# Layer 0 post-mixer norm: sum of squares folded and split for a float32r matmul, with the lambda arithmetic moved into the output projection

A Trainium2 kernel in raw Bass, reviewed for correctness before it was run.

## The reference

~~~python
import math
import jax, jax.numpy as jnp
from jax import lax
import numpy as np
D_MODEL = 1024
BATCH = 1
SEQ = 512
DEPTH = 2
CHUNK = 64
N_META = 16
N_MIXERS = 2
D_FF = 4 * D_MODEL
EPS = 1e-6
M_HEADS = 8
M_DQK = D_MODEL // (2 * M_HEADS)
M_DV = D_MODEL // M_HEADS
M_QK = M_HEADS * M_DQK
M_V = M_HEADS * M_DV
M_IN = 2 * M_QK + 2 * M_V + 2 * M_HEADS
M_CHUNK = 64
A_HEADS = 8
A_DH = D_MODEL // (2 * A_HEADS)
A_DV = 2 * A_DH
Q_BLOCK = 128
SUBLN_EPS = 1e-5
N_MLSTM = (DEPTH + 1) // 2
N_DIFF = DEPTH // 2
kernel_name = "hybrid_mlstm_diffattn_stream_encoder"
def rmsnorm(x, g, eps=EPS):
    xf = x.astype(jnp.float32)
    y = xf * lax.rsqrt(jnp.mean(xf * xf, axis=-1, keepdims=True) + eps)
    return (y * g.astype(jnp.float32)).astype(x.dtype)
def chunk_end(p):
    if p < N_META:
        return N_META
    return N_META + ((p - N_META) // CHUNK + 1) * CHUNK
def mlstm_mixer(h, w_in, b_gate, head_gain, w_out):
    B, L, _ = h.shape
    f32 = jnp.float32
    proj = (h @ w_in).astype(f32)
    q, k, v, o, gates = jnp.split(proj, [M_QK, 2 * M_QK, 2 * M_QK + M_V, 2 * M_QK + 2 * M_V], axis=-1)
    gates = gates + b_gate.astype(f32)
    ig, fg = gates[..., :M_HEADS], gates[..., M_HEADS:]
    pad = (-L) % M_CHUNK
    Lp = L + pad
    nc = Lp // M_CHUNK
    def to_chunks(t, d):
        t = jnp.pad(t, ((0, 0), (0, pad), (0, 0)))
        return t.reshape(B, nc, M_CHUNK, M_HEADS, d).transpose(0, 3, 1, 2, 4)
    def gate_chunks(g):
        g = jnp.pad(g, ((0, 0), (0, pad), (0, 0)))
        return g.reshape(B, nc, M_CHUNK, M_HEADS).transpose(0, 3, 1, 2)
    qc = to_chunks(q, M_DQK) * (M_DQK ** -0.5)
    kc = to_chunks(k, M_DQK)
    vc = to_chunks(v, M_DV)
    igc = gate_chunks(ig)
    lfc = gate_chunks(jax.nn.log_sigmoid(fg))
    b = jnp.cumsum(lfc, axis=-1)
    b_end = b[..., -1]
    a = b_end[..., None] - b + igc
    def step(carry, inp):
        C, n, m = carry
        k_s, v_s, a_s, be = inp
        m_new = jnp.maximum(be + m, jnp.max(a_s, axis=-1))
        decay = jnp.exp(be + m - m_new)
        w = jnp.exp(a_s - m_new[..., None])
        C_new = decay[..., None, None] * C + jnp.einsum('bhs,bhsd,bhse->bhde', w, k_s, v_s)
        n_new = decay[..., None] * n + jnp.einsum('bhs,bhsd->bhd', w, k_s)
        return (C_new, n_new, m_new), (C, n, m)
    init = (jnp.zeros((B, M_HEADS, M_DQK, M_DV), f32),
            jnp.zeros((B, M_HEADS, M_DQK), f32),
            jnp.zeros((B, M_HEADS), f32))
    xs = (kc.transpose(2, 0, 1, 3, 4), vc.transpose(2, 0, 1, 3, 4),
          a.transpose(2, 0, 1, 3), b_end.transpose(2, 0, 1))
    _, (C_prev, n_prev, m_prev) = lax.scan(step, init, xs)
    C_prev = C_prev.transpose(1, 2, 0, 3, 4)
    n_prev = n_prev.transpose(1, 2, 0, 3)
    m_prev = m_prev.transpose(1, 2, 0)
    causal = np.tril(np.ones((M_CHUNK, M_CHUNK), dtype=bool))
    log_d = jnp.where(causal, b[..., :, None] - b[..., None, :] + igc[..., None, :], -jnp.inf)
    m_inter = b + m_prev[..., None]
    m_t = jnp.maximum(m_inter, jnp.max(log_d, axis=-1))
    d_mat = jnp.exp(log_d - m_t[..., None])
    s = jnp.einsum('bhctd,bhcsd->bhcts', qc, kc) * d_mat
    inter = jnp.exp(m_inter - m_t)
    num = (inter[..., None] * jnp.einsum('bhctd,bhcde->bhcte', qc, C_prev)
           + jnp.einsum('bhcts,bhcse->bhcte', s, vc))
    den = inter * jnp.einsum('bhctd,bhcd->bhct', qc, n_prev) + jnp.sum(s, axis=-1)
    hh = num / jnp.maximum(jnp.abs(den), jnp.exp(-m_t))[..., None]
    hh = hh.transpose(0, 2, 3, 1, 4).reshape(B, Lp, M_HEADS, M_DV)[:, :L]
    hh = hh * lax.rsqrt(jnp.mean(hh * hh, axis=-1, keepdims=True) + EPS)
    hh = hh * head_gain.astype(f32).reshape(M_HEADS, M_DV)
    out = (jax.nn.sigmoid(o) * hh.reshape(B, L, M_V)).astype(h.dtype)
    return out @ w_out
def diff_attention(h, w_in, lam_vecs, head_gain, w_out, layer_idx):
    B, L, _ = h.shape
    f32 = jnp.float32
    lambda_init = 0.8 - 0.6 * math.exp(-0.3 * layer_idx)
    proj = h @ w_in
    q, k, v = jnp.split(proj, 3, axis=-1)
    q = (q.astype(f32) * (A_DH ** -0.5)).reshape(B, L, A_HEADS, 2, A_DH)
    k = k.astype(f32).reshape(B, L, A_HEADS, 2, A_DH)
    v = v.astype(f32).reshape(B, L, A_HEADS, A_DV)
    lv = lam_vecs.astype(f32)
    lam = jnp.exp(jnp.sum(lv[0] * lv[1])) - jnp.exp(jnp.sum(lv[2] * lv[3])) + lambda_init
    pos = np.arange(L)
    cid = np.where(pos < N_META, 0, 1 + (pos - N_META) // CHUNK)
    outs = []
    for s0 in range(0, L, Q_BLOCK):
        e0 = min(s0 + Q_BLOCK, L)
        ke = min(L, chunk_end(e0 - 1))
        mask = cid[None, :ke] <= cid[s0:e0, None]
        sc = jnp.einsum('bqhcd,bkhcd->bhcqk', q[:, s0:e0], k[:, :ke])
        p = jax.nn.softmax(jnp.where(mask, sc, -jnp.inf), axis=-1)
        attn = p[:, :, 0] - lam * p[:, :, 1]
        outs.append(jnp.einsum('bhqk,bkhe->bqhe', attn, v[:, :ke]))
    o = jnp.concatenate(outs, axis=1)
    o = o * lax.rsqrt(jnp.mean(o * o, axis=-1, keepdims=True) + SUBLN_EPS)
    o = o * head_gain.astype(f32).reshape(A_HEADS, A_DV) * (1.0 - lambda_init)
    return o.reshape(B, L, A_HEADS * A_DV).astype(h.dtype) @ w_out
def sq_relu_mlp(y, w_up, w_down):
    u = y @ w_up
    return jnp.square(jax.nn.relu(u)) @ w_down
def setup_inputs(seed: int = 0) -> dict:
    key = jax.random.key(seed)
    ks = jax.random.split(key, 16)
    nrm = jax.random.normal
    f32 = jnp.float32
    x = nrm(ks[0], (BATCH, SEQ, D_MODEL), f32)
    meta_tokens = nrm(ks[1], (N_META, D_MODEL), f32)
    norm_gains = 1.0 + 0.02 * nrm(ks[2], (DEPTH, 2, D_MODEL), f32)
    mlstm_w_in = nrm(ks[3], (N_MLSTM, D_MODEL, M_IN), f32) * D_MODEL ** -0.5
    ig_bias = 0.1 * nrm(ks[4], (N_MLSTM, M_HEADS), f32)
    fg_bias = jnp.linspace(3.0, 6.0, M_HEADS, dtype=f32)[None, :] + 0.1 * nrm(ks[5], (N_MLSTM, M_HEADS), f32)
    mlstm_b_gate = jnp.concatenate([ig_bias, fg_bias], axis=-1)
    mlstm_head_gain = 1.0 + 0.02 * nrm(ks[6], (N_MLSTM, M_V), f32)
    mlstm_w_out = nrm(ks[7], (N_MLSTM, M_V, D_MODEL), f32) * M_V ** -0.5
    diff_w_in = nrm(ks[8], (N_DIFF, D_MODEL, 3 * D_MODEL), f32) * D_MODEL ** -0.5
    diff_lambda = 0.1 * nrm(ks[9], (N_DIFF, 4, A_DH), f32)
    diff_head_gain = 1.0 + 0.02 * nrm(ks[10], (N_DIFF, A_HEADS * A_DV), f32)
    diff_w_out = nrm(ks[11], (N_DIFF, A_HEADS * A_DV, D_MODEL), f32) * (A_HEADS * A_DV) ** -0.5
    mlp_w_up = nrm(ks[12], (DEPTH, D_MODEL, D_FF), f32) * D_MODEL ** -0.5
    mlp_w_down = nrm(ks[13], (DEPTH, D_FF, D_MODEL), f32) * D_FF ** -0.5
    final_gain = 1.0 + 0.02 * nrm(ks[14], (D_MODEL,), f32)
    return {"x": x, "meta_tokens": meta_tokens, "norm_gains": norm_gains,
            "mlstm_w_in": mlstm_w_in, "mlstm_b_gate": mlstm_b_gate,
            "mlstm_head_gain": mlstm_head_gain, "mlstm_w_out": mlstm_w_out,
            "diff_w_in": diff_w_in, "diff_lambda": diff_lambda,
            "diff_head_gain": diff_head_gain, "diff_w_out": diff_w_out,
            "mlp_w_up": mlp_w_up, "mlp_w_down": mlp_w_down, "final_gain": final_gain}
def reference(x, meta_tokens, norm_gains, mlstm_w_in, mlstm_b_gate, mlstm_head_gain, mlstm_w_out,
              diff_w_in, diff_lambda, diff_head_gain, diff_w_out, mlp_w_up, mlp_w_down, final_gain):
    B = x.shape[0]
    meta = jnp.broadcast_to(meta_tokens.astype(x.dtype)[None], (B, N_META, D_MODEL))
    h = jnp.concatenate([meta, x], axis=1)
    for i in range(DEPTH):
        j = i // N_MIXERS
        y = rmsnorm(h, norm_gains[i, 0])
        if i % N_MIXERS == 0:
            y = mlstm_mixer(y, mlstm_w_in[j], mlstm_b_gate[j], mlstm_head_gain[j], mlstm_w_out[j])
        else:
            y = diff_attention(y, diff_w_in[j], diff_lambda[j], diff_head_gain[j], diff_w_out[j], i)
        h = h + y
        h = h + sq_relu_mlp(rmsnorm(h, norm_gains[i, 1]), mlp_w_up[i], mlp_w_down[i])
    h = rmsnorm(h, final_gain)
    return h[:, N_META:]
_drawn_inputs = setup_inputs
def setup_inputs(seed=0):
    import zlib
    import numpy as np
    out = dict(_drawn_inputs(seed))
    spreads = {}
    factors = {'mlstm_head_gain': 5.08, 'diff_lambda': 8.0, 'diff_head_gain': 7.245, 'final_gain': 2.853}
    for name, (base, spread) in spreads.items():
        noise = np.random.default_rng([zlib.crc32(name.encode()), seed]).standard_normal(out[name].shape)
        drawn = base * np.exp(spread * noise) if base else spread * noise
        out[name] = __import__('jax').numpy.asarray(drawn.astype(out[name].dtype))
    for name, factor in factors.items():
        out[name] = (out[name] * factor).astype(out[name].dtype)
    return out
~~~

## The kernel before

This version passed the check below.

Parts that the change does not touch are left out, as marked.

~~~python
from contextlib import ExitStack
import math
import concourse.bass as bass
from concourse import mybir
ALU = mybir.AluOpType
ACT = mybir.ActivationFunctionType
AX = mybir.AxisListType
F32 = mybir.dt.float32
F32R = mybir.dt.float32r
BF16 = mybir.dt.bfloat16
ds = bass.ds
P = 128
D = 1024
NMETA = 16
X = 512
T = NMETA + X
HALF = T // 2
CB = D // P
FF = 4096
GROUPS = FF // D
HEADS = 8
DQK = 64
GATE_COL = 3072
FG_ROW = 32
EPS = 1e-6
SUBLN_EPS = 1e-5
LAMBDA_INIT = 0.8 - 0.6 * math.exp(-0.3)
NEG = -1e30
SCORE_SCALE = DQK ** -0.5
NM_MAX = 28.0
RING = 4
RAW = 2
AHEAD = 2
CAME = [(0, 0, 0), (9, 9, 8)]
U_IN0, U_OUT0 = 0, 24
U_IN1, U_OUT1 = 32, 56
U_END = 64
PLAIN = 2
PAIRS = 8 * GROUPS
# ... lines 40 to 43 left out
PRODUCTS = ("A11", "A12", "S2", "S3", "S1", "S4", "A22")
# ... lines 45 to 49 left out
DONE = counted(pe_order())
READY = counted((i, e) for i in range(PAIRS) for e in (("A1", "S23", "S14", "A22") if crossed(i) else (0, 1)))
PLAINS = counted((i, m) for i in range(PAIRS) if not crossed(i) for m in range(2))
RANK = counted(i for i in range(PAIRS) if crossed(i))
STEP = (counted(("gain_t", "meta_t0", "gate_mm", "u_t", "m_spread")) | counted(("hm_rd", "ym_hi", "ucol_rd"))
        | counted(("gain_rd", "ym_made", "gwh_done", "gw_ready", "ym_lo")))
N_DONE, N_READY, N_PLAIN, N_CROSSED = (len(x) for x in (DONE, READY, PLAINS, RANK))
SUMS = {"C11": 1, "U2": 2, "U3": 3, "C22": 4, "U4": 5, "C12": 6, "C21": 7}
FREED = {"A12": "C11", "S2": "U2", "S3": "U3", "S1": "U4", "S4": "C12", "A22": "C21"}
SLOT = {"A11": 0, "A12": 1, "S2": 2, "S3": 3, "S1": 4, "S4": 5, "A22": 6}
FORM = {"S1": 0, "S2": 1, "S3": 2, "A22": 3}
UP_BANKS = [(0, 2, 4, 0), (4, 5, 4, 5)]
# ... lines 62 to 65 left out
ALL = [(0, HALF), (HALF, HALF)]
SEQ = [(NMETA, X)]
B_SUM = 6
B_S0, B_ND = 2, 6
QSPLIT = 256
PIECES = [(0, 0, 256, B_S0, 0), (1, 128, 256, B_S0, 256),
# ... lines 72 to 74 left out
DCOL = [sum(q[2] - q[1] for q in PIECES[:n]) for n in range(len(PIECES) + 1)]
DW = DCOL[-1]
D_FULL = DCOL[-2]
P_BANKS = [(B_S0, 384, 0), (B_S0 + 1, 416, 384), (B_S0 + 2, 272, 800), (B_S0 + 3, 272, 1072)]
P_CUTS = [(D_FULL, DW), (0, 800), (800, D_FULL)]
DIAG = [(DCOL[0], 128), (DCOL[1], 128), (DCOL[5], 128), (DCOL[3], 128), (DCOL[6], 16)]
B_SC, B_TR1, B_PV1 = (2, 4), 6, 7
B_V1 = B_SC[1] + 1
LAST_BANKS = [0, 1, 2, 3, 0, 1, 0, 1]
X_BANKS = [4, 5, 2, 3]
OUT_BANKS = [(4, 5), (6, 7), (2, 3), (4, 5)]
TAIL = 4
XH = X // 2
# ... lines 88 to 112 left out
def program(nc, a, out):
    with ExitStack() as ctx:
# ... lines 115 to 176 left out
                                    ("nmbc", [P, T], F32)))
        p16 = place("p16", [P, NMETA], F32R, w0, limit)
        w0 = [arena]
        th = place("th", [P, 4, 4, HALF], F32R, w0, limit)
        t_at = w0[0]
        thf = place("thf", [P, 4, 4, HALF], F32, [arena], limit)
        tl = place("tl", [P, 4, 4, HALF], F32R, w0, limit)
        tf = place("tf", [P, 4, 4, HALF], F32, [t_at], limit)
        r0 = [ring_at]
        hi, lo, lof = [], [], []
        for half, at in ((0, r0), (1, w0)):
            hi.append(place(f"hi{half}", [P, 28, P], F32R, at, limit))
            lo_at = at[0]
            lo.append(place(f"lo{half}", [P, 28, P], F32R, at, limit))
            lof.append(place(f"lof{half}", [P, 28, P], F32, [lo_at], limit))
        u2, u3, u4 = (place(n, [P, HALF], F32, r0, ring_at + 2 * RING * CB * P * 4) for n in ("u2", "u3", "u4"))
        tb = [tbuf, place("tbuf1", [P, T], F32, w0, limit)]
        ab = [abuf, place("abuf1", [P, T], F32, w0, limit)]
        t1 = place("t1", [P, HALF], F32, w0, limit)
        w0 = [a_at]
        gx, gabs, gexp, gln, glf, gone = (place(n, [64, T], F32, w0, a_end)
                                          for n in ("gx", "gabs", "gexp", "gln", "glf", "gone"))
        gi, gb, gu, gm, gnm = (place(n, [HEADS, T], F32, w0, a_end) for n in ("gi", "gb", "gu", "gm", "gnm"))
        graw = place("graw", [P, CB, 16], F32, w0, a_end)
        gwh = place("gwh", [P, CB, 40], F32R, w0, a_end)
        gwl = place("gwl", [P, CB, 40], F32R, w0, a_end)
        lamv = place("lamv", [P, 4, DQK], F32, [arena], limit)
        w0 = [arena]
        vf1 = place("vf1", [P, T], F32, w0, limit)
        qf1 = vf1
        kf1 = place("kf1", [P, T], F32, w0, limit)
        s3 = [ring_at + 3 * CB * P * 4], [ring_at + (RING + 3) * CB * P * 4]
# ... lines 209 to 235 left out
        ps = ctx.enter_context(nc.psum_tensor("ps", [P, 8, 512], F32))
        gate_rows = nc.dram_tensor("gate_rows", [2 * HEADS, T], F32).ap()
        def sem(name):
            return ctx.enter_context(nc.semaphore(name))
        def sems(names):
            return [sem(n) for n in names.split()]
        first_pe, first_act, first_dve = sems("first_pe first_act first_dve")
# ... lines 243 to 249 left out
        split_hi, split_lo, unit_done, evac = sems("split_hi split_lo unit_done evac")
        h_ready, yh_done, y_ready, sq_done, acc_done, sum_done, ln_done, rb_ready = sems(
            "h_ready yh_done y_ready sq_done acc_done sum_done ln_done rb_ready")
        sqa_done, ah_done, a_ready = sems("sqa_done ah_done a_ready")
        m_raw = [sem(f"m_raw{i}") for i in range(RAW)]
        m_hi, m_lo, s_made, m_done, c_done, m_relu, m_evac = sems("m_hi m_lo s_made m_done c_done m_relu m_evac")
        yt_done, t_made, th_done, tl_done, t1_done = sems("yt_done t_made th_done tl_done t1_done")
        gate_dve, gate_act = sems("gate_dve gate_act ")
        sq_hi, sq_lo, sq_hi1, sq_lo1 = sems("sq_hi sq_lo sq_hi1 sq_lo1")
        p_done, ph_done, vh_done, vl_done = sems("p_done ph_done vh_done vl_done")
        stack_hi, stack_lo, v_t, dexp, dready, emn_done = sems(
            "stack_hi stack_lo v_t dexp dready emn_done")
        s_done, p_ready, pv_done, den_done, num_rd, den_sq, x_rd, ssq_done, t_rd = sems(
            "s_done p_ready pv_done den_done num_rd den_sq x_rd ssq_done t_rd")
        dsum_first, dsum_done, dsh_done, dsl_done = sems("dsum_first dsum_done dsh_done dsl_done")
        sq_fold, sq_fold1 = sems("sq_fold sq_fold1")
        fore, aft = slice(0, 64), slice(64, 128)
        lsig, w_done, hln_done, e_done, rs_rd, z_mul, zh_rd, z_ready = sems(
            "lsig w_done hln_done e_done rs_rd z_mul zh_rd z_ready")
        x_in = [sem(f"x_in{i}") for i in range(4)]
        unit_in = [sem(f"unit_in{i}") for i in range(3)]
        half_in = sem("half_in")
        qhi_done, qlo_done, khi_done, klo_done, v_t1, vt_rd1, meta_t, meta_rd = sems(
            "qhi_done qlo_done khi_done klo_done v_t1 vt_rd1 meta_t meta_rd")
        pv_done1, pv_sq1, pv_rd1, ssq_done1, hln_done1, rs_rd1, z_mul1, zh_rd1 = sems(
            "pv_done1 pv_sq1 pv_rd1 ssq_done1 hln_done1 rs_rd1 z_mul1 zh_rd1")
        sc_done = [sem(f"sc_done{c}") for c in range(2)]
        max_done = [sem(f"max_done{c}") for c in range(2)]
        exp_done = [sem(f"exp_done{c}") for c in range(2)]
        rden_rd, e1_rd, attn_rd, at_t, at_rd, atl_rd = sems("rden_rd e1_rd attn_rd at_t at_rd atl_rd")
        mask_base, mask_half, mask_made, qm_done, vtl_rd1, metal_rd, vm_rd1, vm_dup, meta_dup = sems(
# ... lines 281 to 322 left out
        def _(sp):
# ... lines 324 to 331 left out
            load_x(1)
            def load(slot, src, split=None):
                if split is not None:
                    sp.wait_ge(split_lo, split)
# ... lines 336 to 481 left out
        def _(act):
# ... lines 483 to 565 left out
            def step0(hd, par, pair):
# ... lines 567 to 590 left out
                if exists(hd) and nxt:
                    act.wait_ge(dsum_done, hd + 1)
                    copy(dsh[fore, :], dsum[fore, :]).then_inc(dsh_done, 1)
                if nxt:
                    act.wait_ge(evac, n1 * 3 + 1)
# ... lines 596 to 599 left out
                    if first:
# ... lines 601 to 604 left out
                        copy(ucol[0:16, 4, :], ps[0:16, B_SUM, 32:40])
                        copy(gains[:, 32:56], ps[:, B_SUM, 64:88]).then_inc(first_act, 1)
                if exists(hd):
                    act.wait_ge(pv_done, hd + 1)
# ... lines 609 to 617 left out
                def folded_hi():
                    act.wait_ge(sq_fold, hd + 1)
                    copy(sqh[fore, :], abuf[fore, :]).then_inc(sq_hi, 1)
                if nxt and not first:
                    decays(n1, par, pair, folded_hi)
                if exists(hd):
                    act.wait_ge(den_done, hd + 1)
                    nc.scalar.activation(acc[:, 0:QSPLIT], ps[:, B_ND, 0:QSPLIT], ACT.Square)
                    nc.scalar.activation(acc[:, QSPLIT:T], ps[:, B_ND + 1, 0:T - QSPLIT], ACT.Square).then_inc(den_sq, 1)
                    if not nxt:
                        act.wait_ge(unit_done, U_OUT0)
# ... lines 629 to 636 left out
                if exists(hd):
                    act.wait_ge(t_rd, hd + 1)
                    nc.scalar.activation(acc[:, :], acc[:, :], ACT.Ln).then_inc(hln_done, 1)
                    if not nxt:
                        split(U_OUT0 + 3, 3, 0)
                    act.wait_ge(e_done, hd + 1)
                    nc.scalar.activation(acc[:, :], acc[:, :], ACT.Exp).then_inc(rs_rd, 1)
                if nxt:
                    act.wait_ge(v_t, n1 + 1)
# ... lines 646 to 662 left out
                    act.wait_ge(unit_done, (U_OUT0, U_OUT1)[layer] + (1, 8)[i])
                copy(hi[1 - i % 2][:, slots(i, m), :], raw[:, i % 2, :, P * m:P * m + P]).then_inc(m_hi, 1)
            def out_product(layer, base, n, spans):
                for k in range(8):
                    if k < 4:
                        split(base + k + 4, k, layer)
                    elif k < 6:
                        plain_hi(layer, 0, k - 4)
                    act.wait_ge(h_ready, base_h(n) + k + 1)
                    norm_prep(n, k, spans)
                    if k < 4:
                        t0, w = mlp_shape(layer)
                        for f, n0 in ((2, t0), (3, t0 + w)):
                            last = copy(thf[:, f, k, 0:w], h[:, k, n0:n0 + w], gains[:, 8 * n + k:8 * n + k + 1])
                        last.then_inc(yt_done, 1)
            def base_h(n):
                return 8 * (n - 1)
            def mlp(layer, spans):
                t0, w = mlp_shape(layer)
                mid = t0 + w
                items, ranks, norm = layer * N_DONE, layer * N_CROSSED, 2 * layer + 1
                def form_hi(i, group):
                    act.wait_ge(s_made, 4 * (ranks + RANK[i] - 1) + (3 if group == "S23" else 4))
                    act.wait_ge(m_done, items + last_use(i, "S3" if group == "S23" else "S4"))
                    rows = slice(8, 16) if group == "S23" else slice(16, 24)
                    copy(hi[1 - i % 2][:, rows, :], lof[1 - i % 2][:, rows, :]).then_inc(m_hi, 1)
                def natural_hi(i, both):
                    act.wait_ge(m_raw[i % 2], 16 * (PAIRS // 2 * layer + i // 2 + 1))
                    act.wait_ge(m_done, items + last_use(i, "A12" if both else "A22"))
                    if both:
                        copy(hi[1 - i % 2][:, 0:8, :], raw[:, i % 2, :, 0:P]).then_inc(m_hi, 1)
# ... lines 694 to 709 left out
                def last_down(i, m):
# ... lines 711 to 714 left out
                    else:
                        wait(act, acc_done, 32 + k)
                        nc.scalar.activation(abuf[:, NMETA:T], h[:, k, NMETA:T], ACT.Square).then_inc(sq_done, 1)
                        copy(hg[:, k, :], h[:, k, NMETA:T], gains[:, 48 + k:49 + k]).then_inc(hg_done, 1)
                def finish(i, m):
                    if is_up(i):
                        squares(i, m)
                    elif i >= PAIRS - 4:
                        last_down(i, m)
                def forms_hi(n):
                    act.wait_ge(t_made, 16 * layer + 16)
                    f = (2, 1, 0, 3)[n]
                    copy(th[:, f, :, 0:w], tf[:, f, :, 0:w]).then_inc(th_done, 1)
                for i in range(PAIRS):
                    if i == 0:
                        plain_hi(layer, 1, 0)
                        plain_hi(layer, 1, 1)
                        norm_factor(norm, spans)
                        for n in range(4):
                            forms_hi(n)
                    if crossed(i + 1):
                        form_hi(i + 1, "S23")
                    if crossed(i):
                        snap(i)
                    if crossed(i + 1):
                        form_hi(i + 1, "S14")
                    if i > 0 and not in_tail(layer, i - 1):
                        finish(i - 1, 1)
                    if crossed(i + 1):
                        natural_hi(i + 1, False)
                    elif 1 <= i < PAIRS - 1:
                        plain_hi(layer, i + 1, 1)
                    if not crossed(i) and not in_tail(layer, i):
                        if layer == 0 and i == PAIRS - 1:
                            act.wait_ge(m_done, DONE[i, 0])
                            split_unit(U_IN1, 0, 1, 0)
                        finish(i, 0)
                    if i + 2 < PAIRS:
                        if crossed(i + 2):
                            natural_hi(i + 2, True)
                        else:
                            plain_hi(layer, i + 2, 0)
                    elif layer == 0 and i == PAIRS - 1:
                        split_unit(U_IN1 + 1, 1, 1, 0)
                    if crossed(i):
                        squares(i, 0)
                if layer == 0:
                    finish(PAIRS - 1, 1)
            out_product(0, U_OUT0, 1, ALL)
            act.wait_ge(lam_dve, 2)
            nc.scalar.activation(lam[:, 2:4], lam[:, 0:2], ACT.Exp).then_inc(lam_act, 1)
            mlp(0, ALL)
            act.wait_ge(m_done, N_DONE)
            split_unit(U_IN1 + 2, 2, 1, 0)
            norm_factor(2, ALL)
            def scores(n, i, c):
                act.wait_ge(max_done[c], n + 1)
                if c == 0:
                    wait(act, attn_rd, n - 1)
                w = NMETA + P * (i + 1)
                b = B_SC[c]
                src = ps[:, b, 0:w] if i < 3 else ps[:, b:b + 2, 0:HALF]
                e = es[c][i % 2]
                dst = e[:, 0:w] if i < 3 else halves(e[:, :])
                nc.scalar.activation(dst, src, ACT.Exp, bias=stat[:, i % 2, c:c + 1],
                                     accum_out=stat[:, i % 2, 2 + c:3 + c]).then_inc(exp_done[c], 1)
# ... lines 781 to 794 left out
            def step1(hd, par, pair):
# ... lines 796 to 823 left out
                if exists(hd - 1):
# ... lines 825 to 829 left out
                    wait(act, z_ready, hd + (HEADS - 1))
                    copy(zf[:, :], ps[:, B_PV1, :], gains[:, ds(hd + 39, 1)]).then_inc(pv_rd1, 1)
                if exists(hd):
                    turned(hd, hd * 4, 0)
                if exists(hd) and exists(hd - 1):
                    act.wait_ge(sq_fold1, hd)
                    copy(sqh1[fore, :], abuf[fore, NMETA:T]).then_inc(sq_hi1, 1)
                if exists(n1):
                    act.wait_ge(evac, n1 * 3 + (U_IN1 + 1))
# ... lines 839 to 910 left out
        def _(dve):
            V = nc.vector
# ... lines 913 to 1015 left out
            def step0(hd, par, pair):
                n1, nxt = hd + 1, exists(hd + 1)
                first = isinstance(hd, int) and hd < 0
                if exists(hd):
# ... lines 1020 to 1049 left out
                    if nxt:
                        dve.wait_ge(dsh_done, hd + 1)
                        V.tensor_tensor(dsh[aft, :], dsum[fore, :], dsh[fore, :].bitcast(F32), ALU.subtract).then_inc(dsl_done, 1)
                if first:
                    split(3, 0)
# ... lines 1055 to 1060 left out
                elif exists(hd):
                    dve.wait_ge(num_rd, hd + 1)
                    V.tensor_tensor(abuf[fore, :], abuf[fore, :], abuf[aft, :], ALU.add).then_inc(sq_fold, 1)
                if nxt and not first:
                    wait(dve, v_t, n1)
                    scaled(n1 * 3 + 1, 1, ALL, vf0[:, :])
                if exists(hd) and nxt:
                    dve.wait_ge(sq_hi, hd + 1)
                    V.tensor_tensor(sqh[aft, :], abuf[fore, :], sqh[fore, :].bitcast(F32), ALU.subtract).then_inc(sq_lo, 1)
                if exists(hd):
                    dve.wait_ge(den_sq, hd + 1)
                    dve.wait_ge(emn_done, hd + 1)
                    V.tensor_tensor(acc[:, :], acc[:, :], nmbc[par][:, :], ALU.max).then_inc(x_rd, 1)
                if nxt and not first:
                    split(n1 * 3 + 3, 0)
                elif exists(hd) and not nxt:
                    split(U_OUT0 + 2, 2)
                if exists(hd):
# ... lines 1079 to 1082 left out
                    V.scalar_tensor_tensor(acc[:, QSPLIT:T], acc[:, QSPLIT:T], EPS, ps[:, B_ND + 1, 0:T - QSPLIT],
                                           ALU.mult, ALU.add).then_inc(t_rd, 1)
                if nxt and not first:
                    split(n1 * 3 + 4, 1)
                if exists(hd):
                    dve.wait_ge(hln_done, hd + 1)
                    dve.wait_ge(w_done, hd + 1)
                    V.scalar_tensor_tensor(acc[:, :], acc[:, :], -0.5, of[par][:, :], ALU.mult, ALU.add).then_inc(e_done, 1)
                    if not nxt:
                        split(U_OUT0 + 3, 3)
# ... lines 1093 to 1096 left out
                if exists(hd):
                    dve.wait_ge(rs_rd, hd + 1)
                    V.tensor_tensor(nf[:, :], nf[:, :], acc[:, :], ALU.mult).then_inc(z_mul, 1)
                if nxt:
                    dve.wait_ge(vh_done, n1 + 1)
# ... lines 1102 to 1108 left out
            heads_loop(dve, 1, step0, tail=0)
            def residual(u, k, b, spans, ready=None, src=None):
                dve.wait_ge(unit_done, u + 1)
                ins = V.tensor_tensor(tokens(h[:, b, :], spans), src or banks(k, spans), tokens(h[:, b, :], spans), ALU.add)
                ins.then_inc(evac, 1)
                if ready is not None:
                    dve.wait_ge(evac, u + 1)
                    V.nop().then_inc(h_ready, 1)
            def plain_lo(layer, i, m):
                dve.wait_ge(m_hi, layer * N_READY + READY[i, m])
                V.tensor_tensor(lo[1 - i % 2][:, slots(i, m), :], raw[:, i % 2, :, P * m:P * m + P],
                                hi[1 - i % 2][:, slots(i, m), :].bitcast(F32), ALU.subtract).then_inc(m_lo, 1)
            def out_product(layer, base, n, spans):
                for k in range(8):
                    residual(base + k, k, k, spans, ready=n, src=ps[:, 2 * (k % 4):2 * (k % 4) + 2, 0:HALF] if n == 1 else None)
                    if k < 4:
                        split(base + k + 4, k)
                    elif k < 6:
                        plain_lo(layer, 0, k - 4)
                    norm_prep(n, k, spans)
                    y_forms(layer, n, k)
            def y_forms(layer, norm, k):
                t0, w = mlp_shape(layer)
                kb, gain, made = k % 4, gains[:, 8 * norm + k:8 * norm + k + 1], 16 * layer
                first, second = h[:, k, t0:t0 + w], h[:, k, t0 + w:T]
                if k < 4:
                    dve.wait_ge(yt_done, 4 * layer + k + 1)
                    V.scalar_tensor_tensor(tf[:, 0, kb, 0:w], second, gain, thf[:, 2, kb, 0:w],
                                           ALU.mult, ALU.subtract).then_inc(t_made, 1)
                else:
                    dve.wait_ge(t_made, made + kb + 1)
                    for f, x, other in ((1, second, tf[:, 0, kb, 0:w]), (2, second, thf[:, 3, kb, 0:w]), (3, first, tf[:, 1, kb, 0:w])):
                        if f == 3:
                            dve.wait_ge(t_made, made + 4 + 3 * kb + 1)
                        V.scalar_tensor_tensor(tf[:, f, kb, 0:w], x, gain, other, ALU.mult, ALU.subtract).then_inc(t_made, 1)
            def mlp(layer, spans):
                t0, w = mlp_shape(layer)
# ... lines 1146 to 1172 left out
                def total(i, name):
# ... lines 1174 to 1200 left out
                    else:
                        dve.wait_ge(m_done, items + DONE[i, "A22"])
                        dve.wait_ge(c_done, base + SUMS["U3"])
                        o, x, y = tb[1][:, first], u3[:, 0:w], p("A22")
                    V.tensor_tensor(o, x, y, ALU.add).then_inc(c_done, 1)
                def relu(i, m):
                    dve.wait_ge(c_done, 7 * (ranks + RANK[i] - 1) + SUMS["C21" if m else "C12"])
                    V.scalar_tensor_tensor(tb[m][:, t0:T], tb[m][:, t0:T], 0.0, rb[:, t0:T], ALU.max, ALU.mult).then_inc(m_relu, 1)
                def act_lo(i, m):
                    b, k = block_of(i, m), 2 * (i % 8) + m
                    dve.wait_ge(ah_done, b + 1)
                    V.tensor_tensor(al[:, k, t0:T], ab[m][:, t0:T], ah[:, k, t0:T].bitcast(F32), ALU.subtract).then_inc(a_ready, 1)
                def evacuate(i, m):
                    dve.wait_ge(m_done, items + DONE[i, m])
                    src = plain_out(layer, i, m)
                    if is_up(i):
# ... lines 1217 to 1219 left out
                        V.scalar_tensor_tensor(tokens(tb[m][:, :], spans), src, 0.0, tokens(rb[:, :], spans),
                                               ALU.max, ALU.mult).then_inc(m_evac, 1)
                        return
                    k = 2 * (i % 8) + m - 8
                    V.tensor_tensor(tokens(h[:, k, :], spans), src, tokens(h[:, k, :], spans), ALU.add).then_inc(m_evac, 1)
                    if i >= PAIRS - 4:
                        dve.wait_ge(m_evac, layer * N_PLAIN + PLAINS[i, m])
# ... lines 1227 to 1229 left out
                        else:
                            dve.wait_ge(sq_done, 32 + k + 1)
                            if k == 0:
                                V.tensor_copy(acc[:, NMETA:T], abuf[:, NMETA:T]).then_inc(acc_done, 1)
                            else:
                                dve.wait_ge(acc_done, 32 + k)
                                V.tensor_tensor(acc[:, NMETA:T], acc[:, NMETA:T], abuf[:, NMETA:T], ALU.add).then_inc(acc_done, 1)
                def forms_lo(n):
                    f = (2, 1, 0, 3)[n]
# ... lines 1239 to 1289 left out
                        total(i, "U4")
                    if after:
                        form(i + 2, "S1", 0)
                        form(i + 2, "S3", 0)
                    if crossed(i):
                        total(i, "C12")
                    if after:
                        form(i + 2, "S2", 1)
                    if crossed(i):
                        relu(i, 0)
                    if after:
                        form(i + 2, "S4", 3)
                if layer == 0:
                    evacuate(PAIRS - 1, 1)
            out_product(0, U_OUT0, 1, ALL)
            dve.wait_ge(lamv_in, 16)
            V.tensor_tensor(lamv[:, 0, :], lamv[:, 0, :], lamv[:, 1, :], ALU.mult)
            V.tensor_tensor(lamv[:, 2, :], lamv[:, 2, :], lamv[:, 3, :], ALU.mult).then_inc(lam_dve, 1)
            dve.wait_ge(lam_dve, 1)
            V.tensor_reduce(lam[:, 0:2], lamv[:, :, :].rearrange("p (a b) d -> p a b d", b=2)[:, :, 0, :], AX.X, ALU.add).then_inc(lam_dve, 1)
            dve.wait_ge(lam_act, 1)
            V.scalar_tensor_tensor(lam[:, 4:5], lam[:, 3:4], -LAMBDA_INIT, lam[:, 2:3], ALU.add, ALU.subtract).then_inc(lam_dve, 1)
            V.tensor_scalar(gains[:, 40:48], gains[:, 40:48], 1.0 - LAMBDA_INIT, None, ALU.mult).then_inc(lam_dve, 1)
            dve.wait_ge(lam_dve, 4)
            mlp(0, ALL)
            split(U_IN1 + 2, 2)
            dve.wait_ge(mask_base, 3)
            V.tensor_copy(qmask[64:128, :], qmask[0:64, :])
            V.tensor_copy(kmask[64:128, :], kmask[0:64, :]).then_inc(mask_half, 1)
            dve.wait_ge(rb_ready, 3)
            def maxima(n, i):
                for c in range(2):
                    dve.wait_ge(sc_done[c], n + 1)
                    w = NMETA + P * (i + 1)
                    if i < 3:
                        V.tensor_reduce(stat[:, i % 2, c:c + 1], ps[:, B_SC[c], 0:w], AX.X, ALU.max,
                                        negate=True).then_inc(max_done[c], 1)
                    else:
                        V.tensor_reduce(stat[:, i % 2, c:c + 1], ps[:, B_SC[c]:B_SC[c] + 2, 0:HALF], AX.XY, ALU.max,
                                        negate=True).then_inc(max_done[c], 1)
            def weights(hd, n, i):
                w = NMETA + P * (i + 1)
# ... lines 1332 to 1335 left out
                e = es[0][i % 2], es[1][i % 2]
                V.tensor_scalar(e[1][:, 0:w], e[1][:, 0:w], stat[:, i % 2, 5:6], lam[:, 4:5], ALU.mult, ALU.mult).then_inc(e1_rd, 1)
                dve.wait_ge(e1_rd, n + 1)
                wait(dve, at_t, n - 3)
                if i == 0:
                    wait(dve, meta_t, hd)
                V.scalar_tensor_tensor(attn[:, i, 0:w], e[0][:, 0:w], stat[:, i % 2, 4:5], e[1][:, 0:w],
                                       ALU.mult, ALU.add).then_inc(attn_rd, 1)
            def keys_lo(n1, par, c):
                dve.wait_ge(khi_done, n1 * 2 + (c + 1))
# ... lines 1346 to 1368 left out
            def step1(hd, par, pair):
# ... lines 1370 to 1387 left out
                if exists(hd):
                    weights(hd, hd * 4 + 1, 1)
                    if exists(hd - 1):
                        dve.wait_ge(pv_sq1, hd)
                        V.tensor_tensor(abuf[fore, NMETA:T], abuf[fore, NMETA:T], abuf[aft, NMETA:T], ALU.add).then_inc(sq_fold1, 1)
                    turned_lo(hd * 4, 0)
                    maxima(hd * 4 + 2, 2)
# ... lines 1395 to 1422 left out
                if exists(hd - 1):
                    for n, c in enumerate((slice(0, X),) if exists(hd) else (slice(0, XH), slice(XH, X))):
                        dve.wait_ge(rs_rd1, hd + n)
                        V.tensor_tensor(zf[:, c], zf[:, c], acc[:, NMETA + c.start:NMETA + c.stop], ALU.mult).then_inc(z_mul1, 1)
                if exists(n1):
                    wait(dve, v_t1, n1)
# ... lines 1429 to 1447 left out
            def tail_sum(j, part):
                k, cols = 4 + j, tail_tokens(part)
                dve.wait_ge(m_done, tail_count(2 * N_DONE - TAIL, part, j))
                V.tensor_tensor(h[:, k, cols], ps[:, j % 2, 0:XH], h[:, k, cols], ALU.add).then_inc(m_evac, 1)
                if (part, j) == (1, TAIL - 1):
                    return
                dve.wait_ge(sq_done, tail_count(36, part, j))
                dve.wait_ge(acc_done, tail_count(36, part, j - 1) if j > 0 else 36)
                V.tensor_tensor(acc[:, cols], acc[:, cols], abuf[:, cols], ALU.add).then_inc(acc_done, 1)
            def tail_out(part):
                dve.wait_ge(frs, part + 1)
                for i in (2 * part, 2 * part + 1):
                    dve.wait_ge(out_t[1], i + 1)
                    for q in range(2):
                        cols = slice(XH * q, XH * (q + 1))
                        V.tensor_scalar(fin[:, i, X + XH * q:X + XH * (q + 1)], ps[:, OUT_BANKS[i][1], cols], lam[:, i:i + 1], None,
                                        ALU.mult).then_inc(fmul_dve, 1)
            for part in range(2):
                for j in range(TAIL):
# ... lines 1467 to 1471 left out
        def _(pe):
            mm = nc.tensor.matmul
            def blocks(u, slot, mh, ml, spans, bank, free, kb0=0, kb1=CB, block_wait=None):
                if kb0 == 0:
                    pe.wait_ge(split_lo, u + 1)
                    wait(pe, evac, free)
                for kb in range(kb0, kb1):
                    if block_wait is not None:
                        block_wait(kb)
                    for n, (w, m) in enumerate(((wh, mh), (wh, ml), (wl, mh))):
                        for s, (t0, w_) in enumerate(spans):
                            last = mm(ps[:, bank + s, 0:w_], w[:, slot, kb, :], m[:, kb, t0:t0 + w_],
                                      start=(kb == 0 and n == 0), stop=(kb == CB - 1 and n == 2))
                if kb1 == CB:
                    last.then_inc(unit_done, 1)
            def unit(u, k, mh, ml, spans, block_wait=None):
                if len(spans) == 2:
                    blocks(u, k % 4, mh, ml, spans, 2 * (k % 2), u - 1, block_wait=block_wait)
                else:
                    blocks(u, k % 4, mh, ml, spans, k % 4, u - 3, block_wait=block_wait)
            def mean_squares(n, spans, bank=B_SUM):
                pe.wait_ge(acc_done, 8 * n + 8)
                for s, (t0, w) in enumerate(spans):
                    last = mm(ps[:, bank + s, 0:w], ones, acc[:, t0:t0 + w], start=True, stop=True)
                last.then_inc(sum_done, 1)
            def y_block(n):
                return lambda kb: pe.wait_ge(y_ready, 8 * n + kb + 1)
            def z_block(layer):
                return lambda kb: pe.wait_ge(z_ready, HEADS * layer + kb + 1)
            def part0(n1, j, kb0, kb1):
                first = isinstance(n1, int) and n1 == 0
                if first and j == 2:
                    pe.wait_ge(ln_done, 1)
                bank = 2 * j if first else B_S0 if j == 1 else 0
                blocks(n1 * 3 + j, j, yh, yl, ALL, bank, 0 if first else n1 * 3 + min(j, 1), kb0, kb1)
            def out_part0(k, kb0, kb1):
                if kb0 == 0 and k == 1:
                    pe.wait_ge(p_done, 3 * HEADS - 1)
                elif kb0 == 0 and k == 2:
                    pe.wait_ge(p_done, 3 * HEADS)
# ... lines 1512 to 1659 left out
            def mlp(layer, spans):
# ... lines 1661 to 1665 left out
                def plain(i, m, first, end):
# ... lines 1667 to 1670 left out
                    for kb in range(first, end):
                        if (i, m) == (0, 0):
                            pe.wait_ge(y_ready, 8 * norm + kb + 1)
                        if not is_up(i) and i % 8 == 4 and m == 0:
                            pe.wait_ge(a_ready, 8 * (4 * layer + i // 8) + kb + 1)
# ... lines 1676 to 1692 left out
                def product(i, name):
# ... lines 1694 to 1698 left out
                    if i == PLAIN and name == "A11":
                        pe.wait_ge(ln_done, norm + 1)
                        pe.wait_ge(evac, u_out + 8)
                    if i == PLAIN and name == "S2":
# ... lines 1703 to 1723 left out
                            last = mm(ps[:, bank, 0:w], x[1 - i % 2][:, row + kb, :], y,
                                      start=(kb == 0 and n == 0), stop=(kb == 3 and n == 2))
                    last.then_inc(m_done, 1)
                for i, item in pe_order():
                    if in_tail(layer, i):
                        continue
                    if not is_up(i) and i % 8 == 4 and item in (0, 1):
                        if item == 0:
                            plain(i, 0, 0, CB - 2)
                            plain(i, 1, 0, CB - 2)
                        plain(i, item, CB - 2, CB)
                    elif item in (0, 1):
                        plain(i, item, 0, CB)
                    if item in (0, 1):
                        if (i, item) == (0, 0):
                            mean_squares(norm, spans)
                        k = 2 * (i - PAIRS + 4) + item
                        if layer == 1 and k >= 2:
                            turn_out(k - 2, (0, 1))
                    else:
                        product(i, item)
            mlp(0, ALL)
            def part(n1, j, kb0, kb1, block_wait=None):
                free = n1 * 3 + (U_IN1 + (-2, 0, 2)[j])
                first = isinstance(n1, int) and n1 == 0
                bank = B_Q1 if j == 0 else 0
                if first:
                    free, bank = U_IN1, (4, 0, B_SUM)[j]
                    if j == 2 and kb0 == 0:
                        pe.wait_ge(ln_done, 3)
                    if j == 0 and kb0 == 0:
# ... lines 1755 to 1945 left out
_INS = ["x", "meta_tokens", "norm_gains", "mlstm_w_in", "mlstm_b_gate", "mlstm_head_gain", "mlstm_w_out",
        "diff_w_in", "diff_lambda", "diff_head_gain", "diff_w_out", "mlp_w_up", "mlp_w_down", "final_gain"]
_OUTS = [((1, X, D), "float32")]
def kernel(**inputs):
# ... lines 1950 to 1955 left out
    for name in _INS:
        arr = _np.ascontiguousarray(inputs[name])
        arrays[f"in_{name}_dram"] = arr
        args[name] = nc.dram_tensor(f"in_{name}_dram", arr.shape, _mybir.dt.from_np(arr.dtype), kind="ExternalInput").ap()
    shape, dtype = _OUTS[0]
    out = nc.dram_tensor("out_0_dram", shape, _mybir.dt.from_np(_np.dtype(dtype)), kind="ExternalOutput").ap()
# ... lines 1962 to 1965 left out
~~~

## The change

The change shortens the path from the mLSTM output projection to the first MLP's norm factor. DVE folds the squared-sum accumulator from 128 partitions to 64. ACT and DVE then split it into a float32r high and low half stacked in one tile, so that one float32r matmul per span replaces the float32 matmul. The differential-attention lambda arithmetic moves into iterations 5 and 6 of the output projection, and one of the four MLP input-form copies runs before the norm factor, to fill waiting time.

~~~diff
--- before.py
+++ after.py
@@ -188,9 +188,11 @@
             hi.append(place(f"hi{half}", [P, 28, P], F32R, at, limit))
             lo_at = at[0]
             lo.append(place(f"lo{half}", [P, 28, P], F32R, at, limit))
             lof.append(place(f"lof{half}", [P, 28, P], F32, [lo_at], limit))
+        sums_at = [r0[0]]
         u2, u3, u4 = (place(n, [P, HALF], F32, r0, ring_at + 2 * RING * CB * P * 4) for n in ("u2", "u3", "u4"))
+        sums = place("sums", [P, T], F32R, sums_at, r0[0])
         tb = [tbuf, place("tbuf1", [P, T], F32, w0, limit)]
         ab = [abuf, place("abuf1", [P, T], F32, w0, limit)]
         t1 = place("t1", [P, HALF], F32, w0, limit)
         w0 = [a_at]
@@ -261,9 +263,9 @@
             "stack_hi stack_lo v_t dexp dready emn_done")
         s_done, p_ready, pv_done, den_done, num_rd, den_sq, x_rd, ssq_done, t_rd = sems(
             "s_done p_ready pv_done den_done num_rd den_sq x_rd ssq_done t_rd")
         dsum_first, dsum_done, dsh_done, dsl_done = sems("dsum_first dsum_done dsh_done dsl_done")
-        sq_fold, sq_fold1 = sems("sq_fold sq_fold1")
+        sq_fold, sq_fold1, sum_fold, sum_hi, sum_lo = sems("sq_fold sq_fold1 sum_fold sum_hi sum_lo")
         fore, aft = slice(0, 64), slice(64, 128)
         lsig, w_done, hln_done, e_done, rs_rd, z_mul, zh_rd, z_ready = sems(
             "lsig w_done hln_done e_done rs_rd z_mul zh_rd z_ready")
         x_in = [sem(f"x_in{i}") for i in range(4)]
@@ -674,8 +676,14 @@
                         t0, w = mlp_shape(layer)
                         for f, n0 in ((2, t0), (3, t0 + w)):
                             last = copy(thf[:, f, k, 0:w], h[:, k, n0:n0 + w], gains[:, 8 * n + k:8 * n + k + 1])
                         last.then_inc(yt_done, 1)
+                    if layer == 0 and k == 5:
+                        act.wait_ge(lam_dve, 2)
+                        nc.scalar.activation(lam[:, 2:4], lam[:, 0:2], ACT.Exp).then_inc(lam_act, 1)
+                if layer == 0:
+                    act.wait_ge(sum_fold, 1)
+                    copy(sums[fore, :], acc[fore, :]).then_inc(sum_hi, 1)
             def base_h(n):
                 return 8 * (n - 1)
             def mlp(layer, spans):
                 t0, w = mlp_shape(layer)
@@ -728,10 +736,13 @@
                 for i in range(PAIRS):
                     if i == 0:
                         plain_hi(layer, 1, 0)
                         plain_hi(layer, 1, 1)
+                        ahead = 1 if layer == 0 else 0
+                        for n in range(ahead):
+                            forms_hi(n)
                         norm_factor(norm, spans)
-                        for n in range(4):
+                        for n in range(ahead, 4):
                             forms_hi(n)
                     if crossed(i + 1):
                         form_hi(i + 1, "S23")
                     if crossed(i):
@@ -760,10 +771,8 @@
                         squares(i, 0)
                 if layer == 0:
                     finish(PAIRS - 1, 1)
             out_product(0, U_OUT0, 1, ALL)
-            act.wait_ge(lam_dve, 2)
-            nc.scalar.activation(lam[:, 2:4], lam[:, 0:2], ACT.Exp).then_inc(lam_act, 1)
             mlp(0, ALL)
             act.wait_ge(m_done, N_DONE)
             split_unit(U_IN1 + 2, 2, 1, 0)
             norm_factor(2, ALL)
@@ -1125,9 +1134,29 @@
                         split(base + k + 4, k)
                     elif k < 6:
                         plain_lo(layer, 0, k - 4)
                     norm_prep(n, k, spans)
+                    if layer == 0 and k == CB - 1:
+                        dve.wait_ge(acc_done, 8 * n + 8)
+                        V.tensor_tensor(acc[fore, :], acc[fore, :], acc[aft, :], ALU.add).then_inc(sum_fold, 1)
                     y_forms(layer, n, k)
+                    if layer == 0 and k == 5:
+                        lam_sums()
+                    if layer == 0 and k == 6:
+                        lam_factors()
+                if layer == 0:
+                    dve.wait_ge(sum_hi, 1)
+                    V.tensor_tensor(sums[aft, :], acc[fore, :], sums[fore, :].bitcast(F32), ALU.subtract).then_inc(sum_lo, 1)
+            def lam_sums():
+                dve.wait_ge(lamv_in, 16)
+                V.tensor_tensor(lamv[:, 0, :], lamv[:, 0, :], lamv[:, 1, :], ALU.mult)
+                V.tensor_tensor(lamv[:, 2, :], lamv[:, 2, :], lamv[:, 3, :], ALU.mult).then_inc(lam_dve, 1)
+                dve.wait_ge(lam_dve, 1)
+                V.tensor_reduce(lam[:, 0:2], lamv[:, :, :].rearrange("p (a b) d -> p a b d", b=2)[:, :, 0, :], AX.X, ALU.add).then_inc(lam_dve, 1)
+            def lam_factors():
+                dve.wait_ge(lam_act, 1)
+                V.scalar_tensor_tensor(lam[:, 4:5], lam[:, 3:4], -LAMBDA_INIT, lam[:, 2:3], ALU.add, ALU.subtract).then_inc(lam_dve, 1)
+                V.tensor_scalar(gains[:, 40:48], gains[:, 40:48], 1.0 - LAMBDA_INIT, None, ALU.mult).then_inc(lam_dve, 1)
             def y_forms(layer, norm, k):
                 t0, w = mlp_shape(layer)
                 kb, gain, made = k % 4, gains[:, 8 * norm + k:8 * norm + k + 1], 16 * layer
                 first, second = h[:, k, t0:t0 + w], h[:, k, t0 + w:T]
@@ -1301,16 +1330,8 @@
                         form(i + 2, "S4", 3)
                 if layer == 0:
                     evacuate(PAIRS - 1, 1)
             out_product(0, U_OUT0, 1, ALL)
-            dve.wait_ge(lamv_in, 16)
-            V.tensor_tensor(lamv[:, 0, :], lamv[:, 0, :], lamv[:, 1, :], ALU.mult)
-            V.tensor_tensor(lamv[:, 2, :], lamv[:, 2, :], lamv[:, 3, :], ALU.mult).then_inc(lam_dve, 1)
-            dve.wait_ge(lam_dve, 1)
-            V.tensor_reduce(lam[:, 0:2], lamv[:, :, :].rearrange("p (a b) d -> p a b d", b=2)[:, :, 0, :], AX.X, ALU.add).then_inc(lam_dve, 1)
-            dve.wait_ge(lam_act, 1)
-            V.scalar_tensor_tensor(lam[:, 4:5], lam[:, 3:4], -LAMBDA_INIT, lam[:, 2:3], ALU.add, ALU.subtract).then_inc(lam_dve, 1)
-            V.tensor_scalar(gains[:, 40:48], gains[:, 40:48], 1.0 - LAMBDA_INIT, None, ALU.mult).then_inc(lam_dve, 1)
             dve.wait_ge(lam_dve, 4)
             mlp(0, ALL)
             split(U_IN1 + 2, 2)
             dve.wait_ge(mask_base, 3)
@@ -1492,8 +1513,13 @@
             def mean_squares(n, spans, bank=B_SUM):
                 pe.wait_ge(acc_done, 8 * n + 8)
                 for s, (t0, w) in enumerate(spans):
                     last = mm(ps[:, bank + s, 0:w], ones, acc[:, t0:t0 + w], start=True, stop=True)
+                last.then_inc(sum_done, 1)
+            def folded_squares(spans):
+                pe.wait_ge(sum_lo, 1)
+                for s, (t0, w) in enumerate(spans):
+                    last = mm(ps[:, B_SUM + s, 0:w], ones_r[:, :], sums[:, t0:t0 + w], start=True, stop=True)
                 last.then_inc(sum_done, 1)
             def y_block(n):
                 return lambda kb: pe.wait_ge(y_ready, 8 * n + kb + 1)
             def z_block(layer):
@@ -1735,9 +1761,12 @@
                     elif item in (0, 1):
                         plain(i, item, 0, CB)
                     if item in (0, 1):
                         if (i, item) == (0, 0):
-                            mean_squares(norm, spans)
+                            if layer == 0:
+                                folded_squares(spans)
+                            else:
+                                mean_squares(norm, spans)
                         k = 2 * (i - PAIRS + 4) + item
                         if layer == 1 and k >= 2:
                             turn_out(k - 2, (0, 1))
                     else:
~~~

## The check

The check is the build for the chip, then a run in the instruction-level simulator with its race detector on. The run must end, and the outputs must be finite and agree with the reference within bounds. The ways it can end:

A. it passes
B. a data race: two accesses to the same memory (SBUF, PSUM or DRAM) that nothing orders, a PSUM bank conflict among them
C. a semaphore race: a wait that different increments can meet, or an increment or clear that is not ordered with a wait and can change what the wait sees
D. deadlock or hang: instructions wait on each other for ever, whether the build finds the cycle, the simulator stops, or the run times out
E. NaN or inf turns up in an output or on the way
F. wrong values: finite, but they differ from the reference by more than the check allows
G. a read of memory that was never written or still holds another tile's data, or an access out of bounds
H. the build refuses the kernel: no space, an operand or instruction that the hardware rules do not allow, or a check of the builder such as low-precision accumulation
I. the chip stops the program with an error

## The review, before the run

**Placement of `sums`.** It starts where `u2` starts. `hi0` and `lo0` take 2 × 28 × 128 × 4 = 28672 bytes of the ring, so `sums` begins at `ring_at + 28672`. It needs 528 × 4 = 2112 bytes of the 3168 held by `u2`, `u3` and `u4`, so the limit holds. The address is the last slot of the low-half weight ring, which output unit 7 reads.
- PE's last read there is closed by a chain: `residual` waits `unit_done`, then `h_ready`, the square, `acc_done` 16, `sum_fold`, and ACT's copy.
- The next writer is the U2 total at pair 2. It follows PE products issued after the folded matmul. It also follows the norm-factor path that waits on `sum_done`.
- Early writes to `hi[0]` and `lo[0]` end below 28672.

**`acc`.** `dve.wait_ge(acc_done, 8 * n + 8)` is 16, the same count that the old PE wait used. The fold runs in place on DVE. ACT reads after `sum_fold`. DVE subtracts after `sum_hi`, and PE reads after `sum_lo`. Each of these semaphores has one increment and one threshold of 1. The next norm rewrites `acc` on DVE after that wait. All 128 rows and 528 columns of `sums` are written.

**Deadlock.**
- DVE reaches `lam_sums` at k=5 after ACT's norm work for k=5. ACT then waits `lam_dve` 2, which needs only `lamv_in` and DVE.
- DVE needs `lam_act` at the end of k=6, and ACT issues that Exp before its own k=6 work.
- At the end, ACT waits `sum_fold`, which DVE signals before its last `y_forms`; DVE then waits `sum_hi`. There is no cycle.
- The early `forms_hi(0)` waits `t_made` 16. That is 4 × 1 + 4 × 3 increments, all made inside `out_product`.
- The lamv load is not shown. It would stall only if the engine that issues it gated it on the end of the output projection, and the overlaid arena gives no reason for that.

**`lamv` against `th`.** `lamv` occupies the first 1024 bytes of the arena, inside `th` form 0. ACT passes `lam_dve` 2 before any `forms_hi`. The early `thf` writes touch only forms 2 and 3. The early copy overwrites `thf` form 2 after every DVE read of it has been counted in `t_made`.

**PSUM.** Banks 6 and 7 held unit 7. Its evacuation precedes `sum_lo`, and `sum_done` still rises once per norm.

**Numerics.** The high and low float32r halves keep nearly float32 accuracy. The result is right if `ones_r` holds 1.0 like `ones`. Its definition is hidden, but the existing stacked `dsh` sums suggest unit weights. Both halves of `sums` are written as float32r, as for `sqh`.

**Least trusted place.** The fold reads `acc[fore, :]` and `acc[aft, :]`, two SBUF inputs starting in quadrants 0 and 2. The next DVE instruction is `y_forms` for k=7, a `scalar_tensor_tensor` with two full-height SBUF inputs.
- Its `t_made` wait is for 4, already met, so nothing waits on the fold.
- First-input and output quadrants are 0 in both instructions, so it is not held.
- By the Trainium skill's "VectorE: DVE Perf Modes" page, both second inputs cover quadrants 2 and 3, so this pair matches the trn2 hang condition.
- The visible older folds are followed, as far as shown, by work that reads PSUM or by a wait that covers the fold.

The same cross-quadrant operand form already builds and simulates here. Nothing shown says that the simulator or its race detector models this silicon hang. It is a real hazard for the chip and a one-wait repair, but probably invisible to this check.

Chances: A 0.66, B 0.07, C 0.02, D 0.13, E 0.01, F 0.04, G 0.01, H 0.05, I 0.01.

Forecast: A

## The result

The version failed with a data race.

~~~text
RaceCondition: Serialization hazard (Vector (DVE) instruction with SBUF inputs in different quadrants then Vector (DVE) read through the second SBUF read interface): the earlier instruction is DVE instruction #364 and engine DVE is only synchronized with DVE instructions through #363 when the current instruction issues; the earlier instruction's two SBUF tensor inputs start in different quadrants (groups of 32 partitions), the current one has two SBUF tensor inputs or may run in a two-port perf mode (trn2: and reads a quadrant of the earlier one's second input), and the engine does not wait until it is empty before any instruction after the earlier one, the current one included: it can hang.
Earlier instruction:
I-3120 : DVE TensorTensor wait:S[acc_done]>=16 out=[dt.float32@acc_59_set:[[528, 64], [1, 528]]] in=[dt.float32@acc_59_set:[[528, 64], [1, 528]], dt.float32@acc_59_set+33792:[[528, 64], [1, 528]]] op=AluOpType.add  update:S[sum_fold]++1
Current instruction:
I-3122 : DVE TensorScalarPtr wait:S[t_made]>=4 out=[dt.float32@tf_108_set+1848:[[4224, 128], [1, 264]]] in=[dt.float32@h_49_set+3960:[[4224, 128], [1, 264]], dt.float32@gains_64_set+15:[[56, 128], [1, 1]], dt.float32@tf_108_set+792:[[4224, 128], [1, 264]]] op0=AluOpType.mult reverse0=False op1=AluOpType.subtract reverse1=False apply_transpose=False is_tensor_scalar_addr=False is_scalar_tensor_tensor=True is_tensor_tensor_scan=False negate_second_output=False  update:S[t_made]++1
~~~

## The repair

A later version passed the same check. Against the failing version:

~~~diff
--- before.py
+++ after.py
@@ -1132,18 +1132,19 @@
                     residual(base + k, k, k, spans, ready=n, src=ps[:, 2 * (k % 4):2 * (k % 4) + 2, 0:HALF] if n == 1 else None)
                     if k < 4:
                         split(base + k + 4, k)
                     elif k < 6:
                         plain_lo(layer, 0, k - 4)
                     norm_prep(n, k, spans)
                     if layer == 0 and k == CB - 1:
                         dve.wait_ge(acc_done, 8 * n + 8)
                         V.tensor_tensor(acc[fore, :], acc[fore, :], acc[aft, :], ALU.add).then_inc(sum_fold, 1)
+                        dve.wait_ge(sum_fold, 1)
                     y_forms(layer, n, k)
                     if layer == 0 and k == 5:
                         lam_sums()
                     if layer == 0 and k == 6:
                         lam_factors()
                 if layer == 0:
                     dve.wait_ge(sum_hi, 1)
                     V.tensor_tensor(sums[aft, :], acc[fore, :], sums[fore, :].bitcast(F32), ALU.subtract).then_inc(sum_lo, 1)
             def lam_sums():
~~~

## Why

**The two instructions.** The new fold is the cause:

`V.tensor_tensor(acc[fore, :], acc[fore, :], acc[aft, :], ALU.add).then_inc(sum_fold, 1)`

`fore` is `slice(0, 64)` and `aft` is `slice(64, 128)`, so its two SBUF inputs start in quadrants 0 and 2. The tool shows the second input at `acc_59_set+33792`, which is 64 rows of 528 elements.

Next, `y_forms(layer, n, k)` runs for k = 7, where kb = 3. In the tool's current instruction, `h_49_set+3960` is 7 × 528 + 264, and `gains_64_set+15` is 8 × 1 + 7. The output offset 1848 is 4 × 264 + 3 × 264, which is form f = 1 of kb = 3. It is therefore the first `scalar_tensor_tensor` that `y_forms` issues in the last `out_product` trip. Its tensor inputs are `h` and `tf`, both 128 partitions high in SBUF.

**Why no wait separates them.** The fold waits `acc_done` 16. That orders it after the last accumulation, which is consistent with the tool's statement that DVE is synchronized through #363 when the fold is #364. The only wait printed on the current instruction is `t_made` 4, from `dve.wait_ge(t_made, made + kb + 1)` with made = 0 and kb = 3. The four form-0 writes of trips 0 to 3 had already supplied those counts. A met count from earlier trips says nothing about the fold. `sum_fold` had one waiter, on ACT, and none on DVE.

**Why the start is not held back.** By the hold model in the Trainium skill's "VectorE: DVE Perf Modes", a Vector instruction starts only after all earlier ones have finished when an input's start quadrant differs from that of the previous first input from the same memory, or when its output quadrant differs from that of the previous output into the same memory. Here the fold's first input and output start in quadrant 0. So do both tensor inputs, the pointer scalar and the output of the `y_forms` instruction. The fold has no pointer scalar, so it does not hold its successor either.

The fold's second input covers quadrants 2 and 3, and the second input of `y_forms` covers all four, so they share a quadrant. The detector reports exactly this as a serialization hazard. No bytes are shared between the two, so it is a race about engine state and not about stale data.

**The repair.** One line is added directly after the fold: `dve.wait_ge(sum_fold, 1)`. The fold raises `sum_fold` on completion, so DVE issues nothing further until the fold has finished. This removes the overlap itself, so it cures the hazard and does not merely silence the check. The later version passed the same check with this line as its only difference. The `sums` placement, the lambda moves, the early `forms_hi` copy and `folded_squares` are unchanged, so none of them caused the failure.

**What the evidence does not settle.** Instruction I-3121 is not printed. One report is shown; the repaired version's pass shows that no fault that this check finds remains once the line is added. Whether this pair would hang in practice was not run.

## On a chip

It could: the pair meets the trn2 hang condition in the Trainium skill's "VectorE: DVE Perf Modes", so the Vector engine could stop and the kernel never end. This rests on that page and on the operands in the tool message; no chip run is shown.

## The review in hindsight

The review named the exact pair, worked out quadrants 0 and 2, saw that `t_made` 4 was already met and that nothing held the second instruction. It then chose A and left B at 0.07.

The step that went wrong is the conclusion "probably invisible to this check", drawn from the true remark "Nothing shown says that the simulator or its race detector models this silicon hang." Absence of a statement was taken as evidence that the check was blind. The support offered, "The same cross-quadrant operand form already builds and simulates here", does not bear on it: the hazard belongs to a pair of instructions, and the review's own preceding point was that the visible older folds are followed by PSUM reads or by covering waits. The older folds' success was therefore just as compatible with a detector that does check the rule.

Before any run, the code showed a documented hazard matched in full, no DVE wait on `sum_fold`, and a check with its race detector on. That called for much more than 0.07 on a report from the race detector, although nothing printed before the run says that it checks this rule. The remaining findings, on placement, counts, deadlock and numerics, agree with the repaired version passing unchanged there.

## What to carry to other kernels

When a change adds a Vector instruction whose two SBUF inputs start in different 32-partition quadrants, read the instructions after it until one waits on it, is an explicit drain, or is held, for instance by a quadrant change. A semaphore wait whose count was met by earlier trips does not count, nor does a wait that another engine makes, unless the Vector engine then waits on a later signal from that engine. In this kernel a Vector-engine wait on the fold's own completion semaphore, which nothing else increments, closed the hazard. An older use of the same operand form that passes does not clear the new one, because the rule also concerns what follows.
